# A change to a kernel

A Trainium2 kernel in raw Bass. Each change is traced through the code before it is run; then its result is given, and at the end why.

## The inputs

From the reference program:

~~~python
D_MODEL = 1024
BATCH = 1
SEQ = 512
DEPTH = 1
MLA_HEADS = 8
MLA_NOPE = 64
MLA_ROPE = 32
MLA_V = 64
MLA_Q_LORA = 512
MLA_KV_LORA = 256
DIL_HEADS = 8
DIL_HEAD_DIM = 64
DIL_PATTERNS = ((128, 1), (512, 4), (2048, 16))
DIL_WIDTH = DIL_HEADS * DIL_HEAD_DIM
MIX_WIDTH = MLA_HEADS * MLA_V + DIL_WIDTH
IN_COLS = MLA_Q_LORA + MLA_KV_LORA + MLA_ROPE + 3 * DIL_WIDTH
SPLITS = (MLA_Q_LORA,
          MLA_Q_LORA + MLA_KV_LORA,
          MLA_Q_LORA + MLA_KV_LORA + MLA_ROPE,
          MLA_Q_LORA + MLA_KV_LORA + MLA_ROPE + DIL_WIDTH,
          MLA_Q_LORA + MLA_KV_LORA + MLA_ROPE + 2 * DIL_WIDTH)
D_FF = 2816
CONV_WIDTH = 3
ROPE_THETA = 10000.0
EPS = 1e-6
Q_BLOCK = 128
NEG_INF = -1e30
DEPTH_2 = 2
MIX_WIDTH_2 = D_MODEL
DA_WIDTH = MIX_WIDTH_2 // 2
SC_WIDTH = MIX_WIDTH_2 // 4
LRU_WIDTH = MIX_WIDTH_2 - DA_WIDTH - SC_WIDTH
DA_HEAD_DIM = 64
DA_HEADS = DA_WIDTH // (2 * DA_HEAD_DIM)
NUM_BUCKETS = 32
MAX_DISTANCE = 128
SUBLN_EPS = 1e-5
SC_KERNEL = 3
def setup_inputs(seed=0):
    out = dict(first_inputs(seed))
    for name, value in second_inputs(seed + 1).items():
        if name != "x":
            out[name + "_2"] = value
    return out
def setup_inputs(seed=0):
    import zlib
    import numpy as np
    out = dict(_drawn_inputs(seed))
    spreads = {}
    factors = {'g_mix_norm': 5.883,
     'g_q_lat': 8.0,
     'g_kv_lat': 3.434,
     'g_mla_q_nope': 8.0,
     'g_mla_q_pe': 8.0,
     'g_mla_k_nope': 8.0,
     'g_mla_k_pe': 8.0,
     'g_dil_q': 8.0,
     'g_dil_k': 8.0,
     'b_conv': 4.054,
     'ffn1_norm_2': 4.244,
     'lam_k1_2': 5.199,
     'lam_k2_2': 8.0,
     'subln_gain_2': 20.081,
     'lru_conv_b_2': 113.392,
     'lru_ba_2': 200.0,
     'lru_bx_2': 200.0,
     'ffn2_norm_2': 6.284,
     'final_norm_2': 20.871,
     'lru_wa_2': 28.008,
     'lru_lambda_2': 25.312,
     'lru_conv_w_2': 8.0,
     'lru_wx_2': 8.0}
    for name, (base, spread) in spreads.items():
        noise = np.random.default_rng([zlib.crc32(name.encode()), seed]).standard_normal(out[name].shape)
        drawn = base * np.exp(spread * noise) if base else spread * noise
        out[name] = __import__('jax').numpy.asarray(drawn.astype(out[name].dtype))
    for name, factor in factors.items():
        out[name] = (out[name] * factor).astype(out[name].dtype)
    return out
~~~

## The kernel

This version passes the check below. Parts that the changes do not touch are left out, as marked.

~~~python
from contextlib import ExitStack
import math
import numpy as np
import concourse.bass as bass
from concourse import mybir
from concourse.alu_op_type import AluOpType as ALU
ACT = mybir.ActivationFunctionType
F32 = mybir.dt.float32
F32R = mybir.dt.float32r
I32 = mybir.dt.int32
P = 128
S = 512
# ... lines 13 to 70 left out
    at, n = {}, 0
# ... lines 72 to 74 left out
        at[name] = n
# ... lines 76 to 78 left out
    at, n = {}, 0
# ... lines 80 to 82 left out
        at[name] = n
# ... lines 84 to 103 left out
class Signals:
# ... lines 105 to 107 left out
    def inc(self, kind, *step, by=1):
        if kind not in self.sems:
            self.sems[kind] = self.ctx.enter_context(self.nc.semaphore("s_" + kind))
# ... lines 111 to 117 left out
    def land(self, kind, *step):
        return self.inc(kind, *step, by=16)
    def at(self, *step):
        if not self.built:
            return None, 0
        kind, v = self.value[step]
        return self.sems[kind], v
# ... lines 125 to 129 left out
def build(nc, wstream, ada_in, x_in, pos_in, cols_in, layer_in, const_in, strip_in, bucket_in, rel_in, lru_in, y_out):
    scratch = nc.dram_tensor("bias_by_distance", (8, 640), F32, kind="Internal").ap()
    strips_dram = nc.dram_tensor("bias_strips", (8, P, S), F32, kind="Internal").ap()
    with ExitStack() as ctx:
        sig = Signals(nc, ctx)
        inc, land, at = sig.inc, sig.land, sig.at
        top = [-(-nc.sbuf_base // 64) * 64]
        def place(name, shape, dt=F32, where=None):
            if where is None:
                where = top[0]
                top[0] += -(-int(np.prod(shape[1:])) * 4 // 32) * 32
                assert top[0] <= nc.sbuf_usable_end, name
# ... lines 142 to 148 left out
        big = top[0]
# ... lines 150 to 166 left out
        at_rstd = top[0]
# ... lines 168 to 175 left out
        kpe = region("kpe", 8, [P, S])
        qn, qp, kn = region("qn", 17, [P, 4, S]), region("qp", 21, [P, 2, S]), region("kn", 4, [P, 4, S])
        qt, kt_ = region("qt", 9, [P, 8, S]), region("kt", 17, [P, 8, S])
        q_turned = region("q_turned", 35.5, [P, 2, S])
# ... lines 180 to 258 left out
        QUERIES = [("qn", 0), ("qn", 1), ("qp", 0), ("qn", 2), ("qn", 3), ("qp", 1)]
        KEYS = [("kn", j) for j in range(4)]
        TURNED = ["pe", ("qp", 0), ("qp", 1)] + [("z", j) for j in range(8)]
        NORMED = ["pe"] + QUERIES + KEYS + [("z", j) for j in range(8)]
        PROJECTED = ["pe"] + QUERIES + KEYS + [("v", i) for i in range(4)]
        UNIT_ENDS = {"pe": UNIT["z", 18], ("qp", 0): N_QB, ("qp", 1): N_QB + 1, ("v", 3): N_KVB}
        SUMS_AFTER = {("qn", 1): 8, ("qn", 2): 9, ("kn", 2): 10}
# ... lines 266 to 271 left out
        def source(t):
            if t == "pe":
                return kpe[0:96, :], 96, "k", cos_k, sin_mla
            kind, n = t
            if kind == "qp":
                return qp[:, n, :], P, "q", cos_q, sin_mla
            if kind in ("qn", "kn"):
                return (qn if kind == "qn" else kn)[:, n, :], P, None, None, None
            return (zq if n < 4 else zk)[:, n % 4, :], P, None, cos_dq if n < 4 else cos_dk, sin_dil
        def pe_program(pe):
# ... lines 282 to 399 left out
            def product(t):
# ... lines 401 to 405 left out
                elif t[0] in ("qn", "qp"):
# ... lines 407 to 412 left out
                elif t[0] == "kn":
# ... lines 414 to 429 left out
            def statistics(t):
# ... lines 431 to 437 left out
                elif t[0] == "qp":
                    w = SEL_P + 4 - 4 * t[1]
                    ins = pe.matmul(bank(3), sel[:, w:w + P], sq[n % 2][:], start=False, stop=(t[1] == 1))
                elif t[0] == "kn":
                    w = SEL_Z + 16 - 2 * t[1]
                    ins = pe.matmul(bank(2), sel[:, w:w + P], sq[n % 2][:], start=False, stop=(t[1] == 3))
                else:
                    w = SEL_Z + 16 - 2 * t[1]
                    pe.wait_ge(*at("sin", ("qp", 0)))
                    ins = pe.matmul(bank(7), sel[:, w:w + P], sq[n % 2][:], start=(t[1] == 0), stop=(t[1] == 7))
                ins.then_inc(*inc("stat", "stat", t))
            def turn(t):
# ... lines 450 to 455 left out
                elif t[0] == "qp":
# ... lines 457 to 459 left out
            def scale(t, b, *free):
                for step in free:
                    pe.wait_ge(*at(*step))
                if t == "rms":
                    pe.wait_ge(*at("r", "kv"))
                    ins = pe.matmul(bank(b), rows[:, 512:640], r_of["kv"][:], start=True, stop=True)
                elif t == "pe":
                    pe.wait_ge(*at("r", "q"))
                    ins = pe.matmul(bank(b, 96), rows_4[:, 192:288], r_of["q"][:], start=True, stop=True)
                elif t[0] == "qn":
                    ins = pe.matmul(bank(b), rows[:, P * t[1]:P * t[1] + P], r_of["q"][:], start=True, stop=True)
                elif t[0] == "qp":
                    ins = pe.matmul(bank(b), rows_4[:, P * t[1]:P * t[1] + P], r_of["q"][:], start=True, stop=True)
                elif t[0] == "kn":
                    pe.wait_ge(*at("r", "kv"))
                    ins = pe.matmul(bank(b), rows[:, P * t[1]:P * t[1] + P], r_of["kv"][:], start=True, stop=True)
                else:
                    pe.wait_ge(*at("r", "z"))
                    ins = pe.matmul(bank(b), rows[:, P * t[1]:P * t[1] + P], r_of["z"][:], start=True, stop=True)
                ins.then_inc(*inc("scale", "scale", t))
            def head_scores(h, *free):
                for step in free:
                    pe.wait_ge(*at(*step))
                pe.wait_ge(*at("head", ("kn", h // 2)))
                pe.wait_ge(*at("k_pe"))
                if h % 4 == 0:
                    pe.wait_ge(*at("q_pe", h // 4))
                if h > 0:
                    pe.wait_ge(*at("top", h - 1))
                for i in Q_ORDER:
                    b, off, _ = QAT[i]
                    ins = pe.matmul(ps[:, b, off:off + P * (i + 1)], qt[0:96, h, P * i:P * (i + 1)], kt_[0:96, h, 0:P * (i + 1)], start=True, stop=True)
                ins.then_inc(*inc("scores", "scores", h))
            def pair_scores(p, step):
                if step == 0:
                    pe.wait_ge(*at("head", ("z", p - 4)))
                    pe.wait_ge(*at("head", ("z", p)))
                    pe.wait_ge(*(at("pair_top", p - 1, 1) if p > 4 else at("top", 7)))
                else:
                    pe.wait_ge(*at("pair_top", p, 0))
                for e, i in MAP_STEP[step]:
                    b, off = MAP_AT[e, i]
                    lo, w = 64 * e, P * (i + 1)
                    ins = pe.matmul(ps[:, b, off:off + w], zq[lo:lo + 64, p - 4, P * i:w], zk[lo:lo + 64, p - 4, 0:w], start=True, stop=True)
                ins.then_inc(*inc("scores", "pair_scores", p, step))
            def head_values(h, *free):
                for step in free:
                    pe.wait_ge(*at(*step))
                pe.wait_ge(*(at("values_ok", h // 2) if h < 8 else at("tile", ("z", 8 + (h - 8) // 2))))
                if h:
                    pe.wait_ge(*at("turned", h - 1, 1))
                src = vt[:, h // 2, :] if h < 8 else zv[:, (h - 8) // 2, :]
                for j in range(4):
                    ins = pe.transpose(ps[:, 4, P * j:P * (j + 1)], src[:, P * j:P * (j + 1)], C("ident"))
                ins.then_inc(*inc("values", "values", h))
            def head_turn(h, banks):
                maps = E[h % 2] if h < 8 else E_pair[h // 2][h % 2]
                pe.wait_ge(*(at("exp", h) if h < 8 else at("norm", h)))
                for b in banks:
                    if b == 2:
                        pe.wait_ge(*at("turned", h, 0))
# ... lines 521 to 527 stand in the diff
                                src, to = QAT[i][2] + P * j, KAT[j][1] + P * (i - j)
                                ins = pe.transpose(ps[:, (3, 4, 3)[b], to:to + P], maps[:, src:src + P], C("ident"))
                    ins.then_inc(*inc("turn", "turn", h, b))
            def head_mix(h, *free):
                e = h % 2
                for step in free:
                    pe.wait_ge(*at(*step))
                pe.wait_ge(*at("vtok", h - e))
                if e == 0 and h:
                    pe.wait_ge(*at("out_lo", h // 2 - 1))
                for i in range(4):
                    if i < 3:
                        pe.wait_ge(*at("turned", h, i))
                    lo = P * i + 64 * e
                    for j in range(i + 1):
                        src = KAT[j][2] + P * (i - j)
                        ins = pe.matmul(ps[:, 5, lo:lo + 64], PT[:, src:src + P], vtok[:, j, 64 * e:64 * e + 64], start=(j == 0), stop=(j == i))
                ins.then_inc(*inc("mix", "mix", h))
            def pair_mix(p):
                pe.wait_ge(*at("vtok", 2 * p))
                pe.wait_ge(*at("out_lo", p - 1))
                for j, b in ((0, 0), (1, 1), (3, 1), (2, 2)):
                    pe.wait_ge(*at("turned", 2 * p + 1, b))
                    src, w = KAT[j][2], S - P * j
                    for e in range(2):
                        ins = pe.matmul(ps[64 * e:64 * e + 64, 5, P * j:S], vtok[:, j, 64 * e:64 * e + 64], PT_pair[e][:, src:src + w], start=(j == 0), stop=(j == 2))
                ins.then_inc(*inc("mix", "pair_mix", p))
            def pair_features(p):
# ... lines 556 to 559 left out
            def z_half(j, half, b, *free):
                u, m = UNIT["z", 6 + j - j % 2 if j < 8 else 6 + j - j % 2], j % 2
                if half == 0:
                    pe.wait_ge(*at("lo", u))
                for step in free:
                    pe.wait_ge(*at(*step))
                for kt in range(4 * half, 4 * half + 4):
                    ins = mm3(bank(b), u % 2, kt * 2 + m, P, ahi[:, kt, :], alo[:, kt, :], kt == 0, kt == DT - 1)
                if half:
                    ins.then_inc(*(inc("unit", "unit", u) if m else inc("tile_mm", "z_mm", j)))
# ... lines 570 to 573 left out
            for n, t in enumerate(PROJECTED):
# ... lines 575 to 577 left out
                    turn(t)
                if t in NORMED:
                    statistics(t)
                if t in SUMS_AFTER:
                    pe.wait_ge(*at(*ada_before))
                    ada_sums(SUMS_AFTER[t], 1, 0)
                    ada_before = ("mod", SUMS_AFTER[t])
                if t == ("v", 0):
                    scale("pe", 0, ("rows",), ("lat_lo", "kv", 0))
                    scale(("qn", 0), 1, ada_before)
                if t == ("v", 2):
                    scale(("qn", 1), 0, ("head", "pe"))
                    scale(("qn", 2), 1, ("head", ("qn", 0)))
            scale(("qn", 3), 3, ("r", "q"))
            scale(("qp", 0), 5, ("tile", ("v", 2)))
            scale(("qp", 1), 4, ("tile", ("v", 3)))
            z_half(0, 0, 6, ("sin", ("qp", 1)))
            z_half(0, 1, 6)
            scale(("kn", 0), 0, ("head", ("qn", 1)))
            z_half(1, 0, 7, ("sin", ("qp", 0)))
            scale("rms", 3, ("head", ("qn", 3)))
            scale(("kn", 1), 5, ("head", ("qp", 0)))
            z_half(1, 1, 7)
            head_scores(0, ("head", ("qn", 2)), ("r", "kv"))
            head_values(0, ("head", ("qp", 1)))
            for h in range(8):
                z_half(h + 2, 0, 6, ("moved", ("z", h + 1 if h else 0)) if h < 7 else ("tile", ("z", 8)))
                if h == 0:
# ... lines 606 to 630 stand in the diff
            z_half(10, 0, 6, ("tile", ("z", 9)))
            pair_scores(4, 0)
            z_half(10, 1, 6)
            pair_features(3)
            scale(("z", 1), 7, ("head", ("z", 4)))
            head_values(8)
            z_half(11, 0, 6, ("tile", ("z", 10)))
            pair_scores(4, 1)
            z_half(11, 1, 6)
            scale(("z", 5), 7, ("head", ("z", 1)))
            def wo_part(c, kts):
                u = N_WO + c // 4
                if kts[0] == 0:
                    pe.wait_ge(*at("lo", u))
                    pe.wait_ge(*(at("x_part", c - 1) if c else at("tile", ("z", 11))))
                    pe.wait_ge(*at("out_lo", 3))
                for kt in kts:
                    ins = mm3(bank(6), u % 2, wo_block(c, kt), P, mla_out[kt][0][:], mla_out[kt][1][:], kt == 0, kt == 3)
                if kts[-1] == 3:
                    ins.then_inc(*(inc("unit", "unit", u) if c % 4 == 3 else inc("tile_mm", "wo_part", c)))
            def wo_rest(c, kts, *free):
                u = N_WO + 2 + c // 4
                pe.wait_ge(*at("lo", u))
                for step in free:
                    pe.wait_ge(*at(*step))
                for kt in kts:
                    ins = mm3(bank(WO_BANK[c]), u % 2, wo_block(c, kt), P, ahi[:, 4 + kt, :], alo[:, 4 + kt, :], kt == 0, kt == 3)
                if kts[-1] == 3:
                    ins.then_inc(*(inc("unit", "unit", u) if c % 4 == 3 else inc("tile_mm", "wo_rest", c)))
            for p in range(4, 8):
# ... lines 661 to 664 left out
                if p < 6:
                    scale(("z", p - 2), 7, ("head", ("z", p + 1)))
                    pe.wait_ge(*at("mod", 14 + p))
                head_turn(2 * p, (0, 1))
                wo_part(c, (2, 3))
                head_turn(2 * p, (2,))
# ... lines 671 to 675 left out
                head_turn(2 * p + 1, (0, 1))
                if p < 6:
                    scale(("z", p + 2), 7, ("head", ("z", p - 2)))
                wo_part(c + 1, (2, 3))
                head_turn(2 * p + 1, (2,))
# ... lines 681 to 690 left out
            for c in range(4, 8):
                wo_rest(c, range(4), {4: ("turned", HEADS - 1, 2), 5: ("turned", HEADS - 1, 1), 6: ("out_lo", 7), 7: ("head", ("z", 7))}[c])
# ... lines 693 to 917 left out
        def act_program(act):
# ... lines 919 to 950 left out
            act.dma_start(cols[:], cols_in).then_inc(*land("d_cols", "cols"))
            act.dma_start(pos_i[:], pos_in).then_inc(*land("d_pos", "pos_i"))
            act.dma_start(const[:, 0:2 * P], const_in[:, 0:2 * P]).then_inc(*land("d_const", "const"))
            act.dma_start(const[:, 2 * P:4 * P], const_in[:, 4 * P:6 * P]).then_inc(*land("d_perm", "perm"))
            for l in range(LAYERS):
                act.dma_start(lc[l][:], layer_in[l]).then_inc(*land("d_lc", "lc", l))
            act.dma_start(rel[:], rel_in).then_inc(*land("d_hot", "rel"))
            act.dma_start(onehot[:], bucket_in[0:32, 0:1280]).then_inc(*land("d_hot", "onehot"))
            act.wait_ge(*at("smalls"))
            act.wait_ge(*at("cols"))
            act.activation(c32[:], cols[:, COL["c"]:COL["c"] + 8].unsqueeze(2).broadcast_to([P, DT, 32]), ACT.Silu)
# ... lines 962 to 1005 left out
            act.dma_start(strip_row[:], strip_in[0]).then_inc(*land("d_strip", "strip", 0))
            for l in range(LAYERS):
                act.dma_start(bd[l][:], lru_in[l]).then_inc(*land("d_bd", "bd", l))
# ... lines 1009 to 1091 left out
            def head_seed(kind, b, n, bias):
                out = seed_of[kind]
                act.wait_ge(*at("r_clear", kind))
                act.wait_ge(*at("stat", {"q": ("qp", 1), "kv": ("kn", 3), "z": ("z", 7)}[kind]))
# ... lines 1096 to 1105 left out
            for t in PROJECTED:
# ... lines 1107 to 1111 left out
                if t == ("kn", 0):
                    act.wait_ge(*at("own"))
                    head_seed("q", 3, 17, Q_EPS)
                if t == ("kn", 1):
# ... lines 1116 to 1120 left out
            def head_exp(h):
                act.wait_ge(*at("top", h))
# ... lines 1123 to 1131 left out
                act.activation(vtok[:], ps[:, 4, :].rearrange("p (j d) -> p j d", j=4), ACT.Copy).then_inc(*inc("vtok", "vtok", h))
            def head_turned(h):
                if h == 9:
                    act.wait_ge(*at("roped", ("z", 7)))
                elif h >= 10:
                    act.wait_ge(*at("pair_mix", h // 2 - 1))
                elif h >= 1:
                    act.wait_ge(*at("mix", h - 1))
                out = PT if h < 8 else PT_pair[h % 2]
                for b, w, to in ((0, 512, 0), (1, 512, 512), (2, 256, 1024)):
                    act.wait_ge(*at("turn", h, b))
                    act.activation(out[:, to:to + w], ps[:, (3, 4, 3)[b], 0:w], ACT.Copy).then_inc(*inc("turned", "turned", h, b))
            def pair_exp(p, step):
                act.wait_ge(*at("pair_top", p, step))
                for e in range(2):
                    st, maps = stat_pair(p, e), E_pair[p][e]
                    for i in MAP_ROWS[step, e][0]:
                        w = slice(QAT[i][2], QAT[i][2] + P * (i + 1))
                        ins = act.activation(maps[:, w], maps[:, w], ACT.Exp, bias=st[:, 4 + i:5 + i], accum_out=st[:, 8 + i:9 + i])
                    ins.then_inc(*inc("exp", "pair_exp", p, step, e))
            def pair_out(p):
                act.wait_ge(*(at("pair_features", p) if p < 4 else at("pair_mix", p)))
                act.activation(mla_out[p][0][:] if p < 4 else ahi[:, p, :], bank(5), ACT.Copy).then_inc(*inc("out_hi", "out_hi", p))
            head_values(0)
            head_exp(0)
            for h in range(8):
                if h % 2 == 0 and h:
# ... lines 1159 to 1166 stand in the diff
                elif h < 7:
                    head_exp(h + 1)
                if h % 2 and h < 7:
                    head_values(h + 1)
            split(13)
            z_out(10, 6)
            pair_out(3)
            head_values(8)
            pair_exp(4, 0)
            z_out(11, 6)
            pair_exp(4, 1)
            for p in range(4, 8):
                if p > 4:
                    head_values(2 * p)
                    pair_out(p - 1)
                if p == 6:
                    split(15)
                head_turned(2 * p)
                if p < 7:
                    pair_exp(p + 1, 0)
                head_turned(2 * p + 1)
                if p < 7:
                    pair_exp(p + 1, 1)
                if p == 4:
                    split(14)
            split(16)
            pair_out(7)
# ... lines 1194 to 1240 left out
            def layer(l):
# ... lines 1242 to 1260 left out
                def turned(h):
                    if h > 0:
                        act.wait_ge(*at("mix2", l, h - 1))
                    for b, w, to in ((0, 512, 0), (1, 512, 512), (2, 256, 1024)):
                        act.wait_ge(*at("turn2", l, h, b))
                        act.activation(PT2[:, to:to + w], ps[:, (3, 4, 3)[b], 0:w], ACT.Copy).then_inc(*inc("turned", "turned2", l, h, b))
# ... lines 1267 to 1318 left out
                turned(0)
# ... lines 1320 to 1328 left out
                turned(1)
# ... lines 1330 to 1337 left out
                turned(2)
# ... lines 1339 to 1350 left out
                turned(3)
# ... lines 1352 to 1380 left out
        def dve_program(dve):
# ... lines 1382 to 1448 left out
            def ada_acc(a):
                k = BY_DVE.index(a)
                part = acc(a)[:].rearrange("p (e n) -> p e n", e=2)
                dve.wait_ge(*at("raw", AT["ada", a]))
                dve.wait_ge(*at("silu_c"))
                if k >= 2:
                    dve.wait_ge(*at("ada_mm", BY_DVE[k - 2]))
                for kt in range(DT):
                    w = raw[AT["ada", a] % 2][:, 2 * kt:2 * kt + 2, :].rearrange("p b n -> p (b n)")
                    c, y = SILU_C[:, kt:kt + 1], part[:, kt % 2, :]
                    if kt < 2:
                        dve.tensor_scalar(y, w, c, None, ALU.mult).then_inc(*inc("ada_part", "ada_part", a, kt))
                    else:
                        dve.wait_ge(*at("ada_part", a, kt - 2))
                        dve.scalar_tensor_tensor(y, w, c, y, ALU.mult, ALU.add).then_inc(*inc("ada_part", "ada_part", a, kt))
                dve.wait_ge(*at("ada_part", a, DT - 1))
                dve.tensor_tensor(part[:, 0, :], part[:, 0, :], part[:, 1, :], ALU.add).then_inc(*inc("ada_part", "ada_sum", a))
            def ada_out(a, b, lo):
                dve.wait_ge(*at("ada_mm", a))
                dve.tensor_tensor(mod[:, 2 * a:2 * a + 2], ps[:, b, lo:lo + 2], cols[:, COL["b_ada"] + 2 * a:COL["b_ada"] + 2 * a + 2], ALU.add)\
                    .then_inc(*inc("mod", "mod", a))
# ... lines 1470 to 1493 left out
            ada_out(4, 2, 8)
# ... lines 1495 to 1499 left out
            ada_out(0, 2, 0)
# ... lines 1501 to 1504 left out
            ada_out(5, 2, 10)
# ... lines 1506 to 1508 left out
            ada_out(1, 2, 2)
# ... lines 1510 to 1513 left out
            ada_out(6, 2, 12)
# ... lines 1515 to 1517 left out
            ada_out(2, 2, 4)
            first_low(4)
            first_low(5)
            ada_out(7, 2, 14)
# ... lines 1522 to 1524 left out
            ada_out(3, 2, 6)
# ... lines 1526 to 1621 left out
            def head_root(kind, b, n, bias):
                y, t, r = seed_of[kind][0:n, :], newton[0:n, :], r_of[kind]
                dve.wait_ge(*at("head_seed", kind))
                dve.wait_ge(*at("stat", {"q": ("qp", 1), "kv": ("kn", 3), "z": ("z", 7)}[kind]))
# ... lines 1626 to 1633 left out
            def head(t, b):
                dve.wait_ge(*at("scale", t))
                tile, rows, _, _, _ = source(t)
                if t[0] in ("qn", "kn"):
                    if t[0] == "kn":
                        dve.wait_ge(*at("head", ("qp", 1)))
                    out, n = (qt, 0) if t[0] == "qn" else (kt_, 2)
                    for e in range(2):
                        w = slice(64 * e, 64 * e + 64)
                        ins = dve.scalar_tensor_tensor(out[0:64, 2 * t[1] + e, :], tile[w], gains[w, n:n + 1], ps[w, b, :], ALU.mult, ALU.mult)
                elif t[0] == "qp":
                    dve.wait_ge(*at("roped", t))
                    ins = dve.tensor_tensor(q_turned[:, t[1], :], tile, bank(b), ALU.mult)
                else:
                    dve.wait_ge(*at("roped", t))
                    ins = dve.tensor_tensor(tile, tile, bank(b, rows), ALU.mult)
                ins.then_inc(*inc("head", "head", t))
            sine("pe")
            ada_acc(8)
            split_queries(1)
            ada_out(8, 1, 0)
            sine(("qp", 0))
            ada_acc(9)
            dve.wait_ge(*at("hi", N_KVB))
            for kt in range(2):
                for e in range(2):
                    hi, lo = (by_heads(w[N_KVB % 2])[:, kt, e, :].rearrange("p (h d) -> p h d", h=8) for w in (whi, wlo))
                    dve.tensor_tensor(lo, of_heads(raw[AT["kvb", 0] % 2])[:, kt, :, e, :], hi.bitcast(F32), ALU.subtract)\
                        .then_inc(*inc("lo_dve", *(("lo", N_KVB) if kt and e else ("lo_kv", kt, e))))
            ada_out(9, 1, 0)
            sine(("qp", 1))
            ada_acc(10)
            head_root("q", 3, 17, Q_EPS)
            split(7)
            ada_out(10, 1, 0)
            head("pe", 0)
            head(("qn", 0), 1)
            head(("qn", 1), 0)
            head_root("kv", 2, 10, KV_EPS)
            head(("qn", 2), 1)
            head(("qn", 3), 3)
            head(("qp", 0), 5)
            head(("qp", 1), 4)
            head(("kn", 0), 0)
            def values_ok(i):
                dve.wait_ge(*at("scale", "rms"))
                dve.wait_ge(*at("tile", ("v", i)))
                dve.tensor_tensor(vt[:, i, :], vt[:, i, :], bank(3), ALU.mult).then_inc(*inc("values_ok", "values_ok", i))
            values_ok(0)
            sine(("z", 0))
            split(8)
            def head_top(h):
                dve.wait_ge(*at("scores", h))
                if h == 0:
                    dve.wait_ge(*at("strip", 0))
                if h >= 2:
                    dve.wait_ge(*at("turn", h - 2, 2))
                st = stat[h % 2]
                for i in Q_ORDER:
                    b, off, to = QAT[i]
                    w = P * (i + 1)
                    dve.tensor_tensor_reduce(out=E[h % 2][:, to:to + w], in0=ps[:, b, off:off + w], in1=strip_row[:, S - w:S],
                                             scale=96.0 ** -0.5, scalar=-3e38, op0=ALU.add, op1=ALU.max,
                                             accum_out=st[:, i:i + 1]).then_inc(*inc("row_max", "row_max", h, i))
                dve.wait_ge(*at("row_max", h, Q_ORDER[-1]))
                dve.tensor_scalar(st[:, 4:8], st[:, 0:4], -1.0, None, ALU.mult).then_inc(*inc("top", "top", h))
            def pair_top(p, step):
                dve.wait_ge(*at("pair_scores", p, step))
                if step == 0 and p == 4:
                    dve.wait_ge(*at("strip", 1))
                elif step == 0:
                    dve.wait_ge(*at("turn", 2 * p - 3, 2))
                for e in range(2):
                    st, maps = stat_pair(p, e), E_pair[p][e]
                    for i in MAP_ROWS[step, e][0]:
                        b, off = MAP_AT[e, i]
                        w, to = P * (i + 1), QAT[i][2]
                        ins = dve.tensor_tensor_reduce(out=maps[:, to:to + w], in0=ps[:, b, off:off + w], in1=strip_row[:, S - w:S],
                                                       scale=64.0 ** -0.5, scalar=-3e38, op0=ALU.add, op1=ALU.max, accum_out=st[:, i:i + 1])
                    ins.then_inc(*inc("row_max", "row_max_p", p, step, e))
                for e in range(2):
                    st, at_ = stat_pair(p, e), MAP_ROWS[step, e][1]
                    dve.wait_ge(*at("row_max_p", p, step, e))
                    ins = dve.tensor_scalar(st[:, 4:8][:, at_], st[:, 0:4][:, at_], -1.0, None, ALU.mult)
                ins.then_inc(*inc("top", "pair_top", p, step))
            def pair_norm(p):
                for e in range(2):
                    st, maps = stat_pair(p, e), E_pair[p][e]
                    dve.wait_ge(*at("pair_exp", p, 1, e))
                    dve.reciprocal(st[:, 12:16], st[:, 8:12]).then_inc(*inc("row_r", "row_r", 2 * p + e))
                    dve.wait_ge(*at("row_r", 2 * p + e))
                    for i in Q_ORDER:
                        w = slice(QAT[i][2], QAT[i][2] + P * (i + 1))
                        ins = dve.tensor_scalar(maps[:, w], maps[:, w], st[:, 12 + i:13 + i], None, ALU.mult)
                    ins.then_inc(*inc("norm", "norm", 2 * p + e))
            def head_sum(h):
                dve.wait_ge(*at("exp", h))
                if h >= 4:
                    dve.wait_ge(*at("otok", h // 2 - 2))
                dve.reciprocal(row_r(h // 2).rearrange("p (i e) -> p e i", e=2)[:, h % 2, :], stat[h % 2][:, 8:12]).then_inc(*inc("row_r", "row_r", h))
            def pair_otok(p):
                dve.wait_ge(*at("mix", 2 * p + 1))
                dve.wait_ge(*at("row_r", 2 * p + 1))
                dve.wait_ge(*(at("pair_features", p - 1) if p else at("k_pe")))
                dve.tensor_tensor(otok1[:].rearrange("p (g d) -> p g d", d=64), ps[:, 5, :].rearrange("p (g d) -> p g d", d=64),
                                  row_r(p).unsqueeze(2).broadcast_to([P, 8, 64]), ALU.mult).then_inc(*inc("otok", "otok", p))
            def pair_out(p):
                hi, lo = mla_out[p] if p < 4 else (ahi[:, p, :], alo[:, p, :])
                dve.wait_ge(*at("out_hi", p))
                dve.tensor_tensor(lo[:] if p < 4 else lo, bank(5), (hi[:] if p < 4 else hi).bitcast(F32), ALU.subtract).then_inc(*inc("out_lo", "out_lo", p))
            head_top(0)
# ... lines 1745 to 1762 stand in the diff
                if h < 7:
                    head_top(h + 1)
                if h < 6:
                    sine(("z", h + 2))
                else:
# ... lines 1768 to 1775 stand in the diff
            pair_top(4, 1)
            head(("z", 5), 7)
            pair_norm(4)
            def x_wo(c):
                j, u = c % 8, N_WO + c // 4
                dve.wait_ge(*(at("unit", u) if c % 4 == 3 else at("wo_part", c) if c < 8 else at("wo_rest", j)))
                if c >= 8:
                    dve.wait_ge(*at("x_part", j))
                if c == 0:
                    dve.wait_ge(*at("mod", 11))
                dve.scalar_tensor_tensor(x[:, j, :], bank(6 if c < 8 else WO_BANK[j]), mod[:, 16 + j:17 + j], x[:, j, :], ALU.mult, ALU.add)\
                    .then_inc(*(inc("x_part", "x_part", j) if c < 8 else inc("x", "x_wo", j)))
            for p in range(4, 8):
                c = 2 * p - 8
                if p > 4:
                    pair_out(p - 1)
                if p == 5:
                    ada_out(19, 3, 0)
                if p < 7:
                    pair_top(p + 1, 0)
                if p < 6:
                    head(("z", p - 2), 7)
                x_wo(c)
                if p == 6:
                    split(15)
                if p < 7:
                    pair_top(p + 1, 1)
                if p < 6:
                    head(("z", p + 2), 7)
# ... lines 1805 to 1838 left out
            def feed_forward(f, sum_key, root_key=None):
                for i in range(HALF):
                    g, v = UNIT["gate" + f, i], UNIT["up" + f, i]
                    if f == "c":
                        if i in (2, 4, 6, 8):
                            ada_acc(19 + i // 2)
# ... lines 1845 to 1852 left out
                        if i in (2, 4, 6, 8):
                            ada_out(19 + i // 2, 7, 0)
# ... lines 1855 to 1889 left out
            def layer(l):
# ... lines 1891 to 1899 left out
                def top(h, step):
# ... lines 1901 to 1918 left out
                    ins.then_inc(*inc("top", "top2", l, h, step))
# ... lines 1920 to 1939 left out
                def sub_scale(h):
# ... lines 1941 to 1951 left out
                    dve.tensor_tensor(otok[:].rearrange("p (i d) -> p i d", i=4), ps[:, 5, :].rearrange("p (i d) -> p i d", i=4),
                                      tiny(h, SCALE).unsqueeze(2).broadcast_to([P, 4, P]), ALU.mult).then_inc(*inc("otok", "otok", l, h))
# ... lines 1954 to 2010 left out
                top(0, 0)
                z_out(8)
                top(0, 1)
# ... lines 2014 to 2017 left out
                top(1, 0)
# ... lines 2019 to 2023 left out
                top(1, 1)
# ... lines 2025 to 2030 left out
                top(2, 0)
# ... lines 2032 to 2036 left out
                top(2, 1)
# ... lines 2038 to 2043 left out
                top(3, 0)
# ... lines 2045 to 2049 left out
                top(3, 1)
# ... lines 2051 to 2096 left out
        def pool_program(pool):
# ... lines 2098 to 2121 left out
            pool.tensor_scalar(Q_EPS, C("ident")[0:17, 16:17], 1e-6 - 1e-12, 1e-12, ALU.mult, ALU.add).then_inc(*inc("constants", "own"))
            pool.wait_ge(*at("dist"))
            pool.dma_start(scratch, dist[:]).then_inc(*land("d_scratch", "scratch"))
            pool.wait_ge(*at("scratch"))
            pool.dma_start(strips_dram, bass.AP(tensor=scratch.tensor, offset=P - 1, ap=[[640, 8], [-1, P], [1, S]]))\
                .then_inc(*land("d_strips", "strips"))
            def rotate(t):
                tile, rows, _, cos, _ = source(t)
                n = TURNED.index(t)
                pool.wait_ge(*(at("moved", t) if t[0] == "z" else at("turned_t", t)))
                pool.wait_ge(*at("cosines", 0 if t[0] == "z" else 1))
                pool.tensor_tensor(tile, tile, cos[0:rows, :], ALU.mult).then_inc(*inc("rotated", "cos_t", t))
                pool.wait_ge(*at("sin", t))
                pool.wait_ge(*at("cos_t", t))
                pool.tensor_tensor(tile, tile, tmp[n % 2][0:rows, :], ALU.add).then_inc(*inc("rotated", "roped", t))
            pool.wait_ge(*at("cols"))
            for r in range(4):
                w, at_ = slice(32 * r, 32 * r + 32), COL["g_dq"]
                pool.tensor_scalar(TURN_GAIN[w], cols[w, at_:at_ + 2], -1.0 if r % 2 else 1.0, None, ALU.mult)\
                    .then_inc(*inc("constants", "turn_gain", r))
                pool.wait_ge(*at("turn_gain", r))
            pool.wait_ge(*at("mod", 3))
            pool.wait_ge(*at("row_one"))
            pool.tensor_copy(rows[:].rearrange("p (r n) -> p r n", n=64), sel[:, ROW_ONE:ROW_ONE + 16].unsqueeze(2).broadcast_to([P, 16, 64]))
            pool.tensor_copy(rows_4[:].rearrange("p (r n) -> p r n", n=32), sel[:, ROW_ONE + 8:ROW_ONE + 17].unsqueeze(2).broadcast_to([P, 9, 32]))\
                .then_inc(*inc("rows", "rows"))
            pool.wait_ge(*at("scaled", "first", DT - 1))
            pool.memset(r_of["kv"][:].bitcast(F32), 0.0).then_inc(*inc("r_clear", "r_clear", "kv"))
# ... lines 2150 to 2155 stand in the diff
                    pool.memset(r_of["z"][:].bitcast(F32), 0.0).then_inc(*inc("r_clear", "r_clear", "z"))
                rotate(("z", j))
            pool.wait_ge(*at("top", 7))
            pool.dma_start(strip_row[:], strip_in[1]).then_inc(*land("d_dil", "strip", 1))
            def strip(l, h, m):
                pool.wait_ge(*at("strips"))
                pool.dma_start(strip2[h % 2][m][:], strips_dram[2 * h + m]).then_inc(*land(f"d_strip{h % 2}{m}", "strip2", l, h, m))
            def feed_forward(f):
                if f == "c":
                    return
                for i in range(HALF):
                    for m in range(2):
                        pool.wait_ge(*at("silu", f, i, m))
                        pool.tensor_tensor(tmp[m][:], tmp[m][:], rstd[:], ALU.mult).then_inc(*inc("silu_r", "silu_r", f, i, m))
            def layer(l):
                feed_forward(f"1{l}")
                pool.wait_ge(*at(f"x_1{l}", DT - 1))
                for h in range(2):
                    for m in range(2):
                        strip(l, h, m)
                def lru_gx(f):
                    pool.wait_ge(*at("gate_x", l, f))
                    pool.tensor_tensor(W[2][:], W[2][:], W[0][:], ALU.mult).then_inc(*inc("lru_gx", "lru_gx", l, f))
                def conv_p(f):
                    pool.wait_ge(*at("z2", l, 16 + f))
                    pool.wait_ge(*at("z2", l, 18 + f))
                    pool.tensor_tensor(z2[:, 18 + f, :], z2[:, 16 + f, :], z2[:, 18 + f, :], ALU.mult).then_inc(*inc("conv_p", "conv_p", l, f))
                for m in range(2):
# ... lines 2184 to 2189 left out
                lru_gx(1)
                conv_p(0)
                conv_p(1)
                feed_forward(f"2{l}")
            for l in range(LAYERS):
                layer(l)
        def sp_program(sp):
            def load(v):
                name, slot, sem = STREAM[v], raw[v % 2], f"ld{v % 2}"
                if v >= 2:
                    gone = STREAM[v - 2]
                    sp.wait_ge(*(at("ada_part", gone[1], DT - 1) if gone[0] == "ada" else at("lo", UNIT[gone])))
                if name[0] == "wo" or name[0][:4] == "wout":
                    pair, half = name[1] % 2, name[1] // 2 if name[0] == "wo" else 1 - name[1] // 2
                    for n in range(2):
                        sp.dma_start(slot[:, 8 * n:8 * n + 8, :], wstream[STORED["w_o" + name[0][2:], 2 * pair + n]][:, 8 * half:8 * half + 8, :])\
                            .then_inc(*(land(sem, "raw", v) if n else land(sem, "raw_half", v)))
                else:
                    sp.dma_start(slot[:], wstream[STORED[name]]).then_inc(*land(sem, "raw", v))
            for n in range(2):
                sp.dma_start(x[:, 4 * n:4 * n + 4, :], x_in[:, 4 * n:4 * n + 4, :]).then_inc(*land(f"d_x{n}", "x", n))
            for a in EARLY:
                if a == 5:
                    load(0)
                sp.dma_start(early[:, a], ada_in[a]).then_inc(*land(f"d_side{a}", "early", a))
            for v in range(1, len(STREAM)):
                load(v)
# ... lines 2217 to 2226 stand in the diff
            for j in (0, 2, 4, 6, 7):
                sp.wait_ge(*at("out", j))
        programs = ((sp_program, nc.sync), (act_program, nc.scalar), (pe_program, nc.tensor), (dve_program, nc.vector),
                    (pool_program, nc.gpsimd))
        for program, _ in programs:
            program(Mute())
        sig.built = True
        sig.count = {}
        for program, engine in programs:
            program(engine)
    return list(range(U_ADA - ADA_EARLY))
def blocks_of(w, order):
    out = np.zeros((len(order), P, P), w.dtype)
    for n, b in enumerate(order):
        if b is not None:
            kt, c, width = b
            out[n, :, :width] = w[kt * P:(kt + 1) * P, c:c + width]
    return out
def wide_order(n, first=0):
    return [(kt, first + 256 * u + P * m, P) for u in range(n) for kt in range(DT) for m in range(2)]
def down_order():
    order = []
    for pair in range(4):
        for part in range(3):
            blocks = [(8 * part + kt, 256 * pair + P * m, P) for kt in range(min(8, FT - 8 * part)) for m in range(2)]
            order += blocks + [None] * (UB - len(blocks))
    return order
# ... lines 2254 to 2384 left out
~~~

## The check

Each version is built for the chip and then run in the instruction-level simulator with its race detector on. The run must end, and the outputs must be finite and agree with the reference within bounds. A version can fail by a data race, a semaphore race, a deadlock, NaN or inf, wrong values, a read of memory that it has not written, or a refusal by the build. The simulator fills memory that was never written with NaN and refuses most reads of bytes that still belong to an earlier tile. The race detector takes semaphore waits and drains, with what follows from them, as order. Queue order serves between TensorE's matmuls and transposes, except in the row-tile case below; on another engine it does not order a compute instruction's write after an earlier compute instruction's read, whatever the distance. It also counts as data races, when nothing orders them, two engines on one PSUM bank and 32-partition quadrant, reads included; two matmuls from different row tiles of one tiling mode into one bank and quadrant; and two Pool instructions in which different Q7 cores both read or both write the same 16 partitions, the cores being counted from each operand's start partition. A wait on an engine's compute instruction covers its earlier compute instructions. Most reads of SBUF or PSUM bytes last written under another tensor's name are refused, padding included.

## Change 1, to the kernel above

~~~diff
--- before.py
+++ after.py
@@ -521,7 +521,7 @@
                     elif b == 1 and h % 2 == 0:
                         pe.wait_ge(*at("vtok", h))
                     else:
-                        pe.wait_ge(*(at("turned", h - 1, 2 - b) if h else at("head", ("kn", 2))))
+                        pe.wait_ge(*(at("turned", h - 1, 2 - b) if h else at("values_ok", 3)))
                     for j in range(4):
                         if KAT[j][0] == b:
                             for i in range(j, 4):
@@ -606,25 +606,31 @@
                     pe.wait_ge(*at("moved", ("z", 1)))
                     statistics(("z", 0))
                     statistics(("z", 1))
-                    scale(("kn", 2), 3, ("values_ok", 3))
+                    scale(("kn", 2), 0, ("top", 0))
+                    scale(("kn", 3), 1)
                 if h % 2 == 0 and h:
                     pair_features(h // 2 - 1)
-                z_half(h + 2, 1, 6)
-                if h == 0:
-                    scale(("kn", 3), 5, ("head", ("kn", 1)))
-                if h < 7:
-                    head_scores(h + 1)
                 if h:
                     pe.wait_ge(*at("mod", 10 + h))
-                head_turn(h, (0, 1))
+                    head_turn(h, (0, 1))
+                z_half(h + 2, 1, 6)
+                if h:
+                    head_turn(h, (2,))
+                else:
+                    head_turn(h, (0, 1))
+                if h < 7:
+                    head_scores(h + 1, *([("head", ("kn", 2)), ("head", ("kn", 3))] if h == 0 else []))
+                if h == 0:
+                    head_turn(h, (2,))
+                    head_mix(h, ("head", ("kn", 1)))
                 if h < 6:
                     statistics(("z", h + 2))
                 elif h == 6:
                     scale(("z", 0), 7)
                 else:
                     scale(("z", 4), 7, ("head", ("z", 0)))
-                head_turn(h, (2,))
-                head_mix(h, *([("head", ("kn", 3))] if h == 0 else []))
+                if h:
+                    head_mix(h)
                 ada_sums(11 + h, 3, 0)
                 if h % 2 and h < 7:
                     head_values(h + 1)
@@ -1159,8 +1165,8 @@
                     pair_out(h // 2 - 1)
                 if h % 2:
                     split(9 + h // 2)
+                head_turned(h)
                 z_out(h + 2, 6)
-                head_turned(h)
                 if h == 5:
                     head_exp(h + 1)
                     head_seed("z", 7, 16, EPS[0:16])
@@ -1745,18 +1751,15 @@
             for i in range(1, 4):
                 values_ok(i)
             head(("kn", 1), 5)
+            head(("kn", 2), 0)
+            head(("kn", 3), 1)
             sine(("z", 1))
-            head(("kn", 2), 3)
-            head(("kn", 3), 5)
             ada_acc(11)
             for h in range(8):
                 if h % 2 == 0 and h:
                     pair_out(h // 2 - 1)
-                if h:
-                    ada_out(10 + h, 3, 0)
                 if h == 6:
                     head_root("z", 7, 16, EPS[0:16])
-                ada_acc(12 + h)
                 if h % 2:
                     split(9 + h // 2)
                 head_sum(h)
@@ -1768,8 +1771,11 @@
                     head(("z", 4 * (h - 6)), 7)
                 if h % 2:
                     pair_otok(h // 2)
-            ada_out(18, 3, 0)
+                ada_out(11 + h, 3, 0)
+                if h < 7:
+                    ada_acc(12 + h)
             pair_top(4, 0)
+            ada_acc(19)
             pair_out(3)
             head(("z", 1), 7)
             split(13)
@@ -2150,6 +2156,8 @@
             pool.memset(r_of["q"][:].bitcast(F32), 0.0).then_inc(*inc("r_clear", "r_clear", "q"))
             for t in ("pe", ("qp", 0), ("qp", 1)):
                 rotate(t)
+            pool.wait_ge(*at("head", ("qp", 1)))
+            pool.dma_start(kt_[64:96, :, :], kpe[64:96, :].unsqueeze(1).broadcast_to([32, 8, S])).then_inc(*land("d_kpe", "k_pe"))
             for j in range(8):
                 if j == 5:
                     pool.wait_ge(*at("scores", 5))
@@ -2217,10 +2225,7 @@
                 if STREAM[v] == UNITS[8]:
                     for n in range(2):
                         sp.wait_ge(*at("head", ("qp", n)))
-                        for i in range(4):
-                            ins = sp.dma_start(qt[64:96, 4 * n + i, :], q_turned[32 * i:32 * i + 32, n, :])
-                            ins.then_inc(*land(f"d_qpe{n}", *(("q_pe", n) if i == 3 else ("q_pe_part", n, i))))
-                    sp.dma_start(kt_[64:96, :, :], kpe[64:96, :].unsqueeze(1).broadcast_to([32, 8, S])).then_inc(*land("d_kpe", "k_pe"))
+                        sp.dma_start(qt[64:96, 4 * n:4 * n + 4, :], q_turned[:, n, :].rearrange("(i p) s -> p i s", i=4)).then_inc(*land(f"d_qpe{n}", "q_pe", n))
             for j, n in ((0, 2), (2, 2), (4, 2), (6, 1), (7, 1)):
                 sp.wait_ge(*at("y", j + n - 1))
                 sp.dma_start(y_out[:, j:j + n, :], x[:, j:j + n, :]).then_inc(*land(f"d_side{j}", "out", j))
~~~

### Trace

1. Hunks in order.
- PE `head_turn`: for h=0, b=0 the wait `("head", ("kn", 2))` becomes `("values_ok", 3)` (bank 3).
- PE head loop: `scale` of kn 2 and kn 3 moves from banks 3 and 5 to banks 0 and 1. Turns move around `z_half` and `head_scores`, and `head_mix(0)` waits for head kn 1.
- ACT: `head_turned(h)` now precedes `z_out(h + 2, 6)`.
- DVE: heads kn 2 and kn 3 read banks 0 and 1 before `sine(("z", 1))`. `ada_out(11+h,3,0)` and `ada_acc(12+h)` go to the end of a trip, and `ada_acc(19)` follows `pair_top(4, 0)`.
- Pool: gains the `kt_[64:96]` DMA, semaphore `d_kpe`.
- SP: loses that DMA. Four DMAs of 32 partitions from `q_turned` become one with `rearrange("(i p) s -> p i s", i=4)`, semaphore `d_qpe{n}`.

2. Bank 3 at h=0. The rms scale sits in bank 3, and DVE reads it in `values_ok(0..3)`. Could the first turn overwrite it early? The turn with b=0 waits for `values_ok` 3, the last reader. The turn with b=1 is bank 4 and waits for `vtok` 0. The turn with b=2 is bank 3 again and waits for `turned` 0,0. Kn 2 no longer uses bank 3, so its old wait is not needed there. Closed by those waits.

3. Banks 0 and 1. Head 0's scores may lie there. `scale(("kn", 2), 0, ("top", 0))` waits until DVE's negation of the row maxima, which itself waits for `row_max` of the last row. A wait on an engine's compute instruction covers its earlier compute instructions, so every score read is over. The kn 3 scale follows on PE. `head_scores(1)` overwrites the banks only after `("head", ("kn", 2))` and `("head", ("kn", 3))`, the two readers. Both heads wait for their own scale and precede everything in the DVE loop. The kn scale order on PE is statistics of z 0 and z 1, scales, then turns; DVE has already issued `sine(("z", 0))`. No cycle shows.

4. Bank 5. `head(("kn", 1), 5)` reads it, and `head_mix(0, ("head", ("kn", 1)))` waits for that. No kn 3 scale is there any more. Closed.

5. Bank 3 with the sums. At trip h, PE runs `head_mix(h)`, which waits for `turned` h,0..2, then `ada_sums(11+h, 3, 0)`. DVE now reads at the end of trip h with `ada_out(11+h)`. At trip h+1 PE waits for `("mod", 10 + h + 1)` = 11+h before the first turn. For h=0 to 1 that is mod 11; for h=3 to 4 it is mod 14; after h=7 the p=4 branch waits for mod 18. All match.

6. Could the moved sums deadlock? DVE trip h needs `scores` h+1, issued by PE in trip h before the mix; then `ada_out(11+h)` needs the sums at trip h's end, which need `ada_acc(11+h)`, issued by DVE at the end of trip h-1 (11 before the loop). Of the moved sums, PE's first turn in trip h+1 needs only mod 11+h. For h=7 the sums 18 use acc 18 from the end of trip 6. `pair_otok` at odd h needs mix h, which precedes. The chain runs forward.

7. Raw slots. `ada_acc(12+h)` now follows `split(9 + h // 2)` at odd h. SP's two-slot load of v waits only for v-2. Swapping two adjacent consumers needs both loaded together, which two slots permit. The STREAM order is left out, so no cycle can be shown.

8. ACT order. `head_turned(h)` needs turns 0, 1 and 2. At h≥1 PE issues turn 2 after `z_half(h + 2, 1, 6)`, which needs bank 6 and the halves, not `z_out(h+2)` of the same trip. `z_half(h+2,0)` waits for moved z h+1, or at h=7 for tile z 8, made in ACT's preceding trip. Turn 2 waits for `turned` h,0, which ACT issues first. At h=0, `head_scores(1)` stands before turn 2 and waits for `top` 0 and the kn heads, none of which needs ACT's later work. No cycle.

9. Pool DMA into `kt_[64:96]`. Region `kt_` is slots 17 to 24, over `qn` (17 to 20) and `qp` (21 and 22). The last readers are the qn and qp heads on DVE; `("head", ("qp", 1))` comes after all of them and after head pe, which wrote `kpe`. `head(("kn", ...))` writes partitions 0 to 63 only. The source keeps partitions in dim 0 with a repeated middle dim, which is legal for a source. `k_pe` keeps a single increment of 16. This closes.

10. SP DMA from `q_turned`. The destination `qt[64:96, 4n:4n+4, :]` is 32 partitions × 4 × 512, in plain form. The source is `q_turned[:, n, :]`, with `q_turned` shaped [P, 2, S] and a row of 1024 fp32 = 4096 bytes. The rearrange gives dims p: [1 row, 32], i: [32 rows, 4], s: [1, 512]. Does dim i reach partitions 32, 64 and 96? The Trainium skill's "DMA: Bandwidth & Descriptors" says the DGE takes an SBUF partition from dim 0 only and applies later steps inside that partition's row; such a pattern builds and mis-addresses.

11. Real numbers for n=0. For i=0 the read is right: partitions 0 to 31. For i=1 it starts 32 × 4096 = 131072 bytes further along the same partition, where `q_turned` owns only 4096 bytes. For i=2 the offset is 262144 bytes, beyond the 224 KiB (229376 bytes) a partition has; for i=3 it is 393216. `q_turned` itself starts at slot 35.5, making this worse. So heads 1 to 3 of each group fetch from outside the tensor and then outside SBUF. The removed code used `q_turned[32 * i:32 * i + 32, n, :]`, with partitions in dim 0 each time. No line restores that.

12. The semaphores there: one increment of 16 meets `at("q_pe", n)`, with no part increments. The order is sound; only the address is wrong.

13. Weighing. Banks, waits and trip order close. The q_turned source is met on every schedule, at the first such DMA, before any score. A bytes-level address model first meets it as a foreign or out-of-range read, before wrong scores could reach an output. A simulator that reads the pattern flat would let it through, and a build check on the partition step is the other possibility. The forecast is an access out of the tensor's bounds.

Verdict before the run: it reads memory that it has not written, or goes out of bounds (chance of passing: 27 in 100).

### Result

The version was refused by the build.

~~~text
AssertionError: Cannot rearrange SBTensorHandle or PSumTensorHandle across different partitions
  line 2386, in kernel: arrays["wstream"] = stream_of(v, build(nc, *args))
  line 2237, in build: program(Mute())
  line 2228, in sp_program: sp.dma_start(qt[64:96, 4 * n:4 * n + 4, :], q_turned[:, n, :].rearrange("(i p) s -> p i s", i=4)).then_inc(*land(f"d_qpe{n}", "q_pe", n))
~~~

## Trying a fix

Steps 10 and 11 found it: the message's line 2228 is the `q_turned` DMA whose `rearrange("(i p) s -> p i s", i=4)` makes partitions step in a later dim. Each block of 32 partitions needs its own DMA, with `q_pe` landing on the fourth.

~~~diff
--- before.py
+++ after.py
@@ -2226,5 +2226,7 @@
                     for n in range(2):
                         sp.wait_ge(*at("head", ("qp", n)))
-                        sp.dma_start(qt[64:96, 4 * n:4 * n + 4, :], q_turned[:, n, :].rearrange("(i p) s -> p i s", i=4)).then_inc(*land(f"d_qpe{n}", "q_pe", n))
+                        for i in range(4):
+                            ins = sp.dma_start(qt[64:96, 4 * n + i, :], q_turned[32 * i:32 * i + 32, n, :])
+                            ins.then_inc(*land(f"d_qpe{n}", *(("q_pe", n) if i == 3 else ("q_pe_part", n, i))))
             for j, n in ((0, 2), (2, 2), (4, 2), (6, 1), (7, 1)):
                 sp.wait_ge(*at("y", j + n - 1))
~~~

Each source now slices partitions in dim 0, so no view crosses partitions. The four increments of 16 bring `d_qpe{n}` to 64 at `q_pe`, so PE waits for all four. The refusal stopped the build before any schedule ran, so a second fault may show: the raw slots after the moved `ada_acc` calls rest on a STREAM order that is left out, and the `kt_` DMA on Pool is issued in a new place. The printed waits close, which favours a pass. Chance of passing: 77 in 100.

The patched version failed with a data race.

~~~text
RaceCondition: Single-core race (core 0)
WRITE(E1_128) without proper synchronization with prior op READ(q_turned_101) that updates s_d_qpe1 to 16, but this WRITE only waited on s_d_qpe1 >= 0. The prior op is SDMA packets on HWDGE queue of SP (qSPDynamicHW) engines 0,1,2,3,4,5,6,7,8,9,10,11,12,13,14,15 (#27 on engine 0).
Prior Instruction I-204 :  SP DMACopy wait:S[s_head]>=7 out=[dt.float32@qt_99_set+264192:[[4096, 32], [1, 512]]] in=[dt.float32@q_turned_101_set+512:[[1024, 32], [1, 512]]] queue=qSPDynamicHW mode=Copy oob_is_err=True cce_op=AluOpType.bypass single_packet=False ant_dge_precooked=False  update:S[s_d_qpe1]+=16
[cut]
~~~

### A second try, on top of the first

The build refusal is gone; a race it hid now shows. The message, cut at its end, sets the write of `E1_128` against I-204, the n=1, i=0 copy from `q_turned`, raising `s_d_qpe1` to 16. `head_top(1)` writes `E[1]` after `scores` 1, but PE waits for `q_pe` 1 only at h=4. Formerly the `kt_` copy followed these copies on SP's queue; a later packet's write in a ring follows earlier packets' reads, so `k_pe` ordered them. The hunk moving that copy to Pool removed this. The repair must hold head 0's scores until all four n=1 copies land. Waiting there, rather than at `head_top(1)`, restores the order for every successor of `scores` 0 or later PE work and keeps the copy on Pool.

~~~diff
--- before.py
+++ after.py
@@ -483,6 +483,7 @@
                 pe.wait_ge(*at("head", ("kn", h // 2)))
                 pe.wait_ge(*at("k_pe"))
-                if h % 4 == 0:
-                    pe.wait_ge(*at("q_pe", h // 4))
+                if h == 0:
+                    for n in range(2):
+                        pe.wait_ge(*at("q_pe", n))
                 if h > 0:
                     pe.wait_ge(*at("top", h - 1))
~~~

PE passes head 0 only at 64 on both `d_qpe0` and `d_qpe1`; `scores` then carries that order to DVE before any `E` write, and heads 4 to 7 follow in PE order. No cycle is expected, since SP issued the old `kt_` copy after the same copies and head 0 already waited for it. The remaining risk is another order lost with that move, around the left-out regions or the earlier `kt_` write, or the STREAM order. Chance of passing: 80 in 100.

The patched version passed the check.

The passing run confirms both parts together for the check; it was not run on a chip. The patch cures the race. Holding head 0's scores for `q_pe` 1 is earlier than the write of `E[1]` needs, though the old `k_pe` wait also held them until those copies' reads were over. The second try's "must hold head 0's scores" is therefore too strong: a wait before head 1's scores would also order that write. The merged load from `q_turned` is given up; the `kt_` copy stays on Pool. The first forecast's "The printed waits close" was false: none held `E[1]` until `q_pe` 1.

## Why change 1 failed

In this builder, `rearrange` on an `SBTensorHandle` or `PSumTensorHandle`, as here, may not move partitions into a later dimension. Python forms the view as an argument in the dry pass `program(Mute())`, before `sig.built = True`. The removed code was protected by plain slices of 32 partitions in dim 0.

The second rule: an engine may overwrite a copy's source only after an awaited completion that covers its reads. When a change moves a copy to another queue, its semaphore stops vouching for the reads of the copies that stood before it in the same rings. Before the change, head 0's `k_pe` wait vouched for the second group's reads as well as for `kt_`. In the patched version the wait for `q_pe` 1 at head 0 does that directly, whichever queue carries the `kt_` copy.

On a chip. The build refuses this version, so no program exists and nothing reaches a chip.

The trace in hindsight. Step 10 found the right operand but drew the wrong outcome for this build. It took from the Trainium skill's "DMA: Bandwidth & Descriptors" that such a pattern builds and mis-addresses, and assumed that `.rearrange` on an SBUF tensor would yield one. Step 11 then worked out offsets for an access pattern that was never created, and step 12 called "only the address" wrong. Step 13 ranked an out-of-bounds read above the build check, although the expression is an argument evaluated on the host before any instruction exists. A fault in forming a view has to be ranked ahead of every simulator fault.

Step 12's "The order is sound" does not hold. The run of the first try showed that `E[1]` was written with nothing ordering it after the second group's reads of `q_turned`. The lines that place `E` are left out, but PE's wait for `q_pe` 1 at h = 4 and the move of `k_pe` to Pool are printed. Step 9 asked what the moved copy itself touches and that its count stays 16. It left out which earlier SP copies' reads its semaphore had covered, so its "This closes" does not hold for the move, and neither does step 13's claim that the waits close. The patched version waits for both groups at head 0.

To carry over. When several DMAs over partition slices are merged into one, check whether the new SBUF view moves partitions out of dim 0. If it does through `rearrange` on an `SBTensorHandle` or `PSumTensorHandle`, this builder refuses the view itself, before any question of addresses arises. When a DMA moves to another queue, list what its semaphore used to order besides itself, and check that each of those is still ordered, adding a wait where nothing else does it.
